# A change to a kernel

A Trainium2 kernel in raw Bass. Each change is traced through the code before it is run; then its result is given, and at the end why.

## The inputs

From the reference program:

~~~python
D_MODEL = 1024
BATCH = 1
SEQ = 512
DEPTH = 2
DEC_BATCH = 8
DEC_SEQ = 1
PAST_LEN = 4096
PAGE_SIZE = 128
N_EVEN = (DEPTH + 1) // 2
N_ODD = DEPTH // 2
D_PLE = 256
EPS = 1e-6
CONV_W = 4
D_A = 512
N_BLK_A = 8
BW_A = D_A // N_BLK_A
LRU_C = 8.0
H_B = 8
HD_B = 64
D_B = H_B * HD_B
R_W = 64
R_A = 64
R_G = 128
D_BPROJ = 3 * D_B + R_W + R_A + R_G
GN_EPS_B = 64e-5
IN_AB = 2 * D_A + D_BPROJ
H_C = 8
P_C = 64
D_C = H_C * P_C
G_C = 2
HG_C = H_C // G_C
N_C = 128
D_XBC = D_C + 2 * G_C * N_C
CHUNK_C = 64
H_D = 4
DK_D = 64
DV_D = 128
K_D = H_D * DK_D
V_D = H_D * DV_D
R_ALPHA = 16
GATE_NORM = 16.0
CHUNK_D = 32
IN_CD = D_C + D_XBC + H_C + 2 * K_D + 2 * V_D + R_ALPHA
D_FF = 2816
N_EXP = 8
TOP_K = 2
D_FF_E = 1408
kernel_name = 'hybrid_rglru_rwkv7_ssd_gla_step'
~~~

The reference program's inputs, by name, type and shape:

~~~text
x_prompt: float32 [1, 512, 1024]
x_sample: float32 [8, 1, 1024]
p_prompt: float32 [2, 1, 512, 256]
p_sample: float32 [2, 8, 1, 256]
state_lru_conv: float32 [1, 8, 3, 512]
state_lru_h: float32 [1, 8, 512]
state_rwkv_shift: float32 [1, 8, 1792]
state_rwkv_wkv: float32 [1, 8, 8, 64, 64]
state_ssd_conv: float32 [1, 8, 3, 1024]
state_ssd: float32 [1, 8, 8, 64, 128]
state_gla: float32 [1, 8, 4, 64, 128]
norm_mix: float32 [2, 1024]
norm_ffn: float32 [2, 1024]
norm_ple: float32 [2, 1024]
w_ple_gate: float32 [2, 1024, 1024]
w_ple_proj: float32 [2, 256, 1024]
norm_final: float32 [1024]
w_in_ab: float32 [1, 1024, 2816]
w_out_ab: float32 [1, 1024, 1024]
lru_conv_w: float32 [1, 4, 512]
lru_conv_b: float32 [1, 512]
lru_w_r: float32 [1, 8, 64, 64]
lru_b_r: float32 [1, 512]
lru_w_i: float32 [1, 8, 64, 64]
lru_b_i: float32 [1, 512]
lru_lambda: float32 [1, 512]
rwkv_mu: float32 [1, 1792]
rwkv_w0: float32 [1, 512]
rwkv_w2: float32 [1, 64, 512]
rwkv_a0: float32 [1, 512]
rwkv_a2: float32 [1, 64, 512]
rwkv_g2: float32 [1, 128, 512]
rwkv_k_k: float32 [1, 512]
rwkv_k_a: float32 [1, 512]
rwkv_r_k: float32 [1, 8, 64]
rwkv_ln_w: float32 [1, 512]
rwkv_ln_b: float32 [1, 512]
ffn_w_gate: float32 [1, 1024, 2816]
ffn_w_up: float32 [1, 1024, 2816]
ffn_w_down: float32 [1, 2816, 1024]
w_in_cd: float32 [1, 1024, 3096]
w_out_cd: float32 [1, 1024, 1024]
ssd_conv_w: float32 [1, 4, 1024]
ssd_conv_b: float32 [1, 1024]
ssd_dt_bias: float32 [1, 8]
ssd_a_log: float32 [1, 8]
ssd_d: float32 [1, 8]
ssd_norm_w: float32 [1, 512]
gla_alpha_up: float32 [1, 16, 256]
gla_alpha_b: float32 [1, 256]
gla_norm_w: float32 [1, 128]
moe_router: float32 [1, 1024, 8]
moe_w_gate: float32 [1, 8, 1024, 1408]
moe_w_up: float32 [1, 8, 1024, 1408]
moe_w_down: float32 [1, 8, 1408, 1024]
~~~

## The kernel

This version passes the check below. Parts that the changes do not touch are left out, as marked.

~~~python
from contextlib import ExitStack
import numpy as np
import concourse.bass as bass
from concourse import mybir
F32 = mybir.dt.float32
ALU = mybir.AluOpType
ACT = mybir.ActivationFunctionType
AX = mybir.AxisListType
P = 128
SEQ = 512
NS = 8
T = SEQ + NS
HALF = T // 2
D = 1024
KD = D // P
# ... lines 16 to 18 left out
KF, KE = FF // P, FFE // P
PAD = 547
SAMP = 3 + SEQ
SHW = 532
C0 = float(np.exp(-0.5))
RING = 6
# ... lines 25 to 34 left out
AB_TILES = [("xa", i) for i in range(4)] + [("x", 12), ("x", 13)] + [("x", i) for i in (4, 5, 6, 7)] \
    + [("x", i) for i in (0, 1, 2, 3)] + [("x", i) for i in (8, 9, 10, 11)] + [("ga", i) for i in range(4)]
NAB = len(AB_TILES)
NCD = 25
Q_AB = 0
Q_OUT0 = Q_AB + NAB
Q_GU = Q_OUT0 + KD
Q_DN = Q_GU + 2 * KF
# ... lines 43 to 46 left out
Q_MOE = Q_PP + 2
PER_E = 2 * KE + KD
# ... lines 49 to 57 left out
        self.sem, self.count, self.base = sem, 0, 0
    def on(self, ins, by=1):
        ins.then_inc(self.sem, by)
        self.count += by
        return ins
    def add(self, n):
        self.count += n
    def at(self, n):
        return self.base + n
# ... lines 67 to 69 left out
    def __call__(self, ins, signal=None):
# ... lines 71 to 74 left out
def build_program(nc, i, o):
    with ExitStack() as ctx:
# ... lines 77 to 79 left out
        def signal(name):
            s = Signal(ctx.enter_context(nc.semaphore(name)))
            signals.append(s)
            return s
# ... lines 84 to 89 left out
        A, B, C = sb("proj", 13796), sb("wide", KF * T), sb("temps", 4 * T + 4 * 548)
# ... lines 91 to 94 left out
        Dm = sb("phase", 3500)
# ... lines 96 to 106 left out
        slab_used = signal("slab_used")
# ... lines 108 to 112 left out
        def slot(q):
            return ring[:, (q % RING) * SLAB:(q % RING + 1) * SLAB]
        def load_slab(sp, q, src, k=None):
            cols = src.shape[-1]
            if k is None:
                if q >= RING:
                    sp.wait_ge(slab_used.sem, q - RING + 1)
            else:
                turn, per = k
                sp.wait_ge(slab_used.sem, q - RING + 1 + per * turn)
# ... lines 123 to 125 left out
            else:
                ins.then_inc(slab_in[q % RING].sem, 16)
        def wait_slab(e, q, k=None):
            n = 16 * (q // RING + 1)
            if k is not None:
                turn, per = k
                n = n + (16 * (per // RING)) * turn
            e.wait_ge(slab_in[q % RING].sem, n)
        def product(pe, dst, slab, kt, rhs, first=True, last=True, width=P, k0=0):
# ... lines 135 to 140 left out
        sq_done, sq_added, norm_sum, norm_root, u_ready = map(signal, (
# ... lines 142 to 171 left out
        def first_product(pe, dst, slab, width=P):
            for n, a in enumerate((0, HALF)):
                for k in range(KD):
                    pe.wait_ge(u_ready.sem, u_ready.at(KD * n + k + 1))
# ... lines 176 to 181 left out
                def _(act):
                    for m in range(KD):
                        square(act, m)
                @block.vector
                def _(dve):
                    for m in range(1, KD):
                        add_square(dve, m)
# ... lines 189 to 193 left out
            def _(sp):
                for n in range(2):
                    resid_in.on(sp.dma_start(h3[:, 4 * n:4 * n + 4, :], i["x"][:, 4 * n:4 * n + 4, :]), 16)
                sp.wait_ge(resid_in.sem, resid_in.count)
                for q in range(RING):
                    load_slab(sp, q, ab_src(q))
            @block.scalar
            def _(act):
                loaded.on(act.dma_start(const[:, :], i["consts"]), 16)
                loaded.on(act.dma_start(vec[:, :], i["vecs"]), 16)
                loaded.on(act.dma_start(Dm[:, 0:2560], i["ph_ab"]), 16)
                loaded.on(act.dma_start(stage[:, 0:240], i["st_ab"]), 16)
                act.wait_ge(resid_in.sem, resid_in.count)
                for m in range(KD):
                    square(act, m)
                act.wait_ge(loaded.sem, loaded.count)
            @block.vector
            def _(dve):
                S = Serial(dve, dve_step)
                S(dve.memset(small[:, 0:1], EPS))
                S(dve.memset(small[:, 1:2], GN_EPS))
                S(dve.memset(small[:, 2:3], 1.0))
                for m in range(1, KD):
                    add_square(dve, m)
# ... lines 218 to 231 left out
        ga = lambda t: A[:, 4 * PAD + t * T:4 * PAD + (t + 1) * T]
# ... lines 233 to 273 left out
        with nc.Block() as block:
            @block.sync
            def _(sp):
                for q in range(RING, NAB):
                    load_slab(sp, q, ab_src(q))
                for q in range(RING):
                    load_slab(sp, Q_OUT0 + q, i["w_out_ab"][q * P:(q + 1) * P, :])
# ... lines 281 to 307 left out
            def _(pe):
                norm_pe(pe)
                for m in range(NAB):
# ... lines 311 to 327 left out
                    if m in (11, 13, 15, 17):
# ... lines 329 to 334 left out
                        for n, (p0, dst) in enumerate(((0, pt(2)), (64, pt(3)))):
# ... lines 336 to 349 left out
            def _(act):
# ... lines 351 to 355 left out
                for m in range(NAB):
                    kind, n = AB_TILES[m]
                    act.wait_ge(slab_used.sem, Q_AB + m + 1)
# ... lines 359 to 368 left out
                    else:
                        evac.on(act.activation(ga(n), src, ACT.Gelu_apprx_tanh))
# ... lines 371 to 408 left out
            def _(dve):
# ... lines 410 to 442 left out
                def shift(n, s=None):
                    x, d = xr(n), td
                    dve.wait_ge(evac.sem, evac.at(1 + AB_TILES.index(("x", n))))
                    S(dve.tensor_tensor(d[:, 0:528], x[:, 0:528], x[:, 1:529], ALU.subtract))
# ... lines 447 to 456 left out
                for t in range(4):
# ... lines 458 to 462 left out
                    S(dve.tensor_tensor(tm(1)[:, 0:SEQ], tm(0)[:, 0:SEQ], sg(t)[:, 0:SEQ], ALU.subtract), cs_ready)
# ... lines 464 to 490 left out
                for t in range(4):
                    dve.wait_ge(evac.sem, evac.at(19 + t))
                    S(dve.tensor_tensor(ga(t), ga(t), ha(t), ALU.mult))
# ... lines 494 to 498 left out
        rwmask, level = Dm[:, 0:192], lambda l: Dm[:, 192 + 64 * l:256 + 64 * l]
        upper, i64, neg64 = Dm[:, 576:640], Dm[:, 640:704], Dm[:, 704:768]
# ... lines 501 to 508 left out
        Qs = Dm[:, 2560:2816].rearrange("p (t q) -> p t q", t=4)
        Zs = [Dm[:, 2816 + 256 * n:3072 + 256 * n].rearrange("p (t q) -> p t q", t=4) for n in range(2)]
        yr = A[:, X0:X0 + 4 * SHW].rearrange("p (t c) -> p t c", t=4)
# ... lines 512 to 517 left out
        g = {n: signal("rw_" + n) for n in names}
# ... lines 519 to 541 left out
        with nc.Block() as block:
            @block.sync
            def _(sp):
                loaded.on(sp.dma_start(Dm[:, 0:768], i["ph_rw"]), 16)
            @block.gpsimd
            def _(pool):
                pool.wait_ge(loaded.sem, loaded.count)
                for s in range(4):
                    w(pool, "al_ready", s + 1)
                    for l in range(5):
                        for cc in range(2):
                            n = slice(4 * cc, 4 * cc + 4)
                            if s or l:
                                w(pool, "g_mm", nth(s, l, cc) - 2)
                            g["next_o"].on(pool.tensor_tensor(OO[:, n], AL[s % 2][:, n], spread(level(l + 1), 4, 1), ALU.mult))
            @block.tensor
            def _(pe):
# ... lines 559 to 584 left out
                def keys(s, cc):
# ... lines 586 to 589 left out
                    for t in range(4):
                        for hh in range(2):
                            for n, unit in enumerate((neg64, i64)):
# ... lines 593 to 722 left out
            def _(act):
# ... lines 724 to 731 left out
                def y_copy(c, half):
                    w(act, "z_sum", 2 * c + half + 1)
                    g["y_read"].on(act.activation(yr[:, 2 * half:2 * half + 2, 64 * c:64 * c + 64], two(y_psum(half)), ACT.Copy))
# ... lines 735 to 769 left out
            def _(dve):
# ... lines 771 to 777 left out
                def first_d(s):
                    S(dve.tensor_tensor(OT, AL[s % 2], spread(level(0), 8, 1), ALU.mult))
                    S(dve.tensor_tensor(DD[s % 2], spread(i64, 8, 1), OT, ALU.subtract))
                def first_e(s):
                    if s >= 2:
                        w(dve, "p_mm", 4 * s - 4)
                    S(dve.tensor_tensor(EE[s % 2], spread(i64, 8, 1), EO, ALU.subtract), g["ee_ready"])
                def update(s, l, cc):
                    n = slice(4 * cc, 4 * cc + 4)
                    w(dve, "eg_mm", nth(s, l, cc))
                    if l < 4:
                        S(dve.tensor_tensor(DD[s % 2][:, n], DD[s % 2][:, n], heads(d_psum(cc)), ALU.subtract))
                    S(dve.tensor_tensor(EE[s % 2][:, n], EE[s % 2][:, n], heads(e_psum(cc)), ALU.subtract), g["de_read"])
# ... lines 791 to 860 left out
        dg_ready, bc_mm, bc_read, st_in, norm_a, norm_b = map(signal, (
            "dg_ready", "bc_mm", "bc_read", "st_in", "norm_a", "norm_b"))
        mean_mm, var_mm, g_mm, sq_ready, root_ready, cent, g_read = map(signal, (
            "mean_mm", "var_mm", "g_mm", "sq_ready", "root_ready", "cent", "g_read"))
        scaled = signal("scaled")
# ... lines 866 to 868 left out
        ysm, ysq = Dm[:, 2560:2592], Dm[:, 2592:2624]
        tb_ = lambda ap: ap.rearrange("p (t b) -> p t b", t=4)
        xk4 = A[:, X0 + 4 * SHW:X0 + 8 * SHW].rearrange("p (t c) -> p t c", c=SHW)
        with nc.Block() as block:
            @block.sync
            def _(sp):
                st_in.on(sp.dma_start(S0, i["s_rw"]), 16)
                stored.on(sp.dma_start(o["wkv_p"], Dm[:, 3072:3328]), 16)
                stored.on(sp.dma_start(o["ab_small"], stage[:, 240:510]), 16)
                sp.wait_ge(dve_step.sem, dve_step.at(1))
                stored.on(sp.dma_start(o["wkv_s"], S1), 16)
                sp.wait_ge(stored.sem, stored.count)
            @block.tensor
            def _(pe):
# ... lines 883 to 890 left out
                def mean(t):
                    mean_mm.on(pe.matmul(gn_bank(t), blk, yr[:, t, 0:SEQ], start=True, stop=True))
# ... lines 893 to 920 left out
            def _(act):
                for t in range(4):
                    act.wait_ge(cent.sem, cent.at(t + 1))
                    sq_ready.on(act.activation(sqr(t), yr[:, t, 0:SEQ], ACT.Square))
# ... lines 925 to 935 left out
            def _(pool):
                S = Serial(pool, pool_step)
                for n, kind in enumerate((SKK, SD, SBB, SK, SR)):
# ... lines 939 to 942 left out
                for t in range(4):
                    y = yr[:, t, 0:SEQ]
# ... lines 945 to 950 left out
            def _(dve):
# ... lines 952 to 957 left out
                def center(t):
                    dve.wait_ge(mean_mm.sem, mean_mm.at(t + 1))
                    S(dve.scalar_tensor_tensor(out=yr[:, t, 0:SEQ], in0=gn_bank(t), scalar=-1.0 / 64,
                                               in1=yr[:, t, 0:SEQ], op0=ALU.mult, op1=ALU.add), cent)
                def scale(t):
                    dve.wait_ge(root_ready.sem, root_ready.at(t + 1))
                    S(dve.reciprocal(sqr(t), sqr(t)))
                    S(dve.tensor_tensor(yr[:, t, 0:SEQ], yr[:, t, 0:SEQ], sqr(t), ALU.mult), scaled)
# ... lines 966 to 982 left out
                S(dve.tensor_tensor(S1, S1, T1, ALU.subtract))
# ... lines 984 to 1008 left out
                S(dve.tensor_tensor(yr[:, :, SEQ:T], tb_(ysm), tb_(ps[1][:, 512:544]), ALU.mult))
        end_of_block()
        silu_done, hid_done = signal("silu_done"), signal("hid_done")
        emb_in = signal("emb_in")
        tmp2 = lambda n: C[:, (n % 2) * T:(n % 2) * T + T]
        hid = lambda k: B[:, k * T:(k + 1) * T]
        def slab_rows(name, n):
            return i[name][bass.ds(n * P, P), :]
# ... lines 1017 to 1029 stand in the diff
                        wait_slab(pe, q0 + m)
                        if m >= 4:
                            pe.wait_ge(evac.sem, evac.at(m - 3))
                        slab_used.on(product(pe, pt(m), slot(q0 + m), KD, rhs))
                @block.vector
                def _(dve):
                    for m in range(KD):
                        dve.wait_ge(slab_used.sem, q0 + m + 1)
                        evac.on(dve.tensor_tensor(h3[:, m, :], pt(m), h3[:, m, :], ALU.add))
                        if m >= 2:
                            add_square(dve, m - 1)
                    add_square(dve, KD - 1)
                @block.scalar
                def _(act):
                    for m in range(KD):
                        act.wait_ge(evac.sem, evac.at(m + 1))
                        square(act, m)
            squares_counted()
# ... lines 1048 to 1055 stand in the diff
        def sub_product(pe, x, name, lhs, kt, rhs):
# ... lines 1057 to 1070 stand in the diff
            S(dve.tensor_tensor(t3, b22, b12, ALU.subtract), signals[2])
            S(dve.tensor_tensor(b12, b21, t2, ALU.subtract), signals[3])
        def ffn_block(gain):
            PAIRS, KH, KU = KF // 2, KF // 2, KD // 2
            NX = 2 * PAIRS
            block3 = lambda col, k: A[:, col:col + k * HALF].rearrange("p (k t) -> p k t", t=HALF)
            tu = [block3(n * KU * HALF, KU) for n in range(3)]
            TD = 3 * KU * HALF
            tdn = [block3(TD + n * KH * HALF, KH) for n in range(3)]
            FREE = TD + 3 * KH * HALF
            SW = [Dm[:, 0:2 * D], A[:, FREE:FREE + 2 * D]]
            sums = lambda x, n: SW[x % 2][:, 512 * n:512 * (n + 1)]
            dsums = lambda n: Dm[:, SLAB * n:SLAB * (n + 1)] if n < 2 else u_sb[:, SLAB * (n - 2):SLAB * (n - 1)]
            p1 = lambda x: C[:, 2 * T + (x % 2) * HALF:2 * T + (x % 2 + 1) * HALF]
            p16 = lambda x: C[:, 3 * T + (x % 2) * HALF:3 * T + (x % 2 + 1) * HALF]
            gate = lambda j, n: C[:, (2 * j + n) * HALF:(2 * j + n + 1) * HALF]
# ... lines 1087 to 1093 stand in the diff
                if key[1] not in ("P3", "P4"):
                    counted += 1
                    nth[key] = counted
            down_mm = lambda d, n: counted + 4 * d + 1 + PRODUCTS.index(n)
            READ = {"P2": 1, "P6": 2, "P5": 5, "P7": 4, "P3": 6, "P4": 7}
            with nc.Block() as block:
                @block.sync
                def _(sp):
                    for n in range(RING, 2 * NX):
                        load_slab(sp, Q_GU + n, slab_rows("w_gu", n))
                    for n in range(2 * KD):
                        load_slab(sp, Q_DN + n, slab_rows("w_dn", n))
# ... lines 1106 to 1119 stand in the diff
                            wait_slab(pool, q + n)
                        pool.wait_ge(slab_used.sem, q - 1 if d else q)
                        weight_sums(pool, dsums, *[slot(q + n)[:, 0:SLAB] for n in range(4)])
                @block.tensor
                def _(pe):
                    norm_pe(pe)
                    lo, hi = u3[:, 0:KU], u3[:, KU:KD]
                    for x, name in order:
                        q = Q_GU + 2 * x
                        if name == "P1":
                            wait_slab(pe, q)
                            if x >= 2:
                                pe.wait_ge(sub_read.sem, sub_read.at(7 * (x - 1)))
                            for k in range(KU):
                                if x == 0:
                                    pe.wait_ge(u_ready.sem, u_ready.at(k + 1))
                                mm = pe.matmul(sub_psum(x, name), slot(q)[:, k * P:(k + 1) * P], lo[:, k, halves[0]],
                                               start=k == 0, stop=k == KU - 1)
                            sub_mm.on(mm)
                        elif name == "P2":
                            if x:
                                pe.wait_ge(p1_copied.sem, p1_copied.at(x))
                            for k in range(KU):
                                if x == 0:
                                    pe.wait_ge(u_ready.sem, u_ready.at(KU + k + 1))
                                mm = pe.matmul(sub_psum(x, name), slot(q)[:, 512 + k * P:512 + (k + 1) * P], hi[:, k, halves[0]],
                                               start=k == 0, stop=k == KU - 1)
                            sub_mm.on(mm)
                        elif name == "P6":
                            if x:
# ... lines 1150 to 1170 stand in the diff
                            if x:
                                pe.wait_ge(sub_read.sem, sub_read.at(7 * (x - 1) + READ["P3"]))
                            else:
# ... lines 1174 to 1180 stand in the diff
                        if d >= 2:
                            pe.wait_ge(evac.sem, evac.at(2 * d - 2))
                        else:
# ... lines 1184 to 1195 stand in the diff
                        sub_mm.on(sub_product(pe, x, "P6", dsums(1), KH, lambda k: tdn[1][:, k]))
                        pe.wait_ge(sub_read.sem, free("P6"))
                        sub_mm.on(sub_product(pe, x, "P5", dsums(0), KH, lambda k: tdn[0][:, k]))
                        pe.wait_ge(sub_read.sem, free("P5"))
                        pe.wait_ge(sum_ready.sem, sum_ready.at(s0 + 3))
                        slab_used.on(sub_product(pe, x, "P7", dsums(2), KH, lambda k: tdn[2][:, k]))
                        pe.wait_ge(sum_ready.sem, sum_ready.at(s0 + 4))
                        slab_used.on(sub_product(pe, x, "P3", dsums(3), KH, lambda k: hid(KH + k)[:, halves[1]]), 2)
# ... lines 1204 to 1206 left out
                        else:
                            pe.wait_ge(sub_read.sem, free("P3"))
                        slab_used.on(sub_product(pe, x, "P4", slot(q + 3), KH, lambda k: hid(k)[:, halves[1]]))
                @block.scalar
                def _(act):
                    norm_act(act)
                    for x in range(NX):
                        m = x // 2
                        act.wait_ge(sub_mm.sem, sub_mm.at(nth[x, "P1"]))
                        p1_copied.on(act.activation(p1(x), sub_psum(x, "P1"), ACT.Copy))
                        if x % 2:
                            for j, n, read in ((0, 0, 1), (1, 1, 5), (0, 1, 6), (1, 0, 7)):
                                act.wait_ge(sub_read.sem, sub_read.at(7 * (x - 1) + read))
                                silu_done.on(act.activation(gate(j, n), gate(j, n), ACT.Silu))
                    for d in range(KU):
                        act.wait_ge(sub_mm.sem, sub_mm.at(down_mm(d, "P1")))
                        p1_copied.on(act.activation(dp1(d), sub_psum(NX + d, "P1"), ACT.Copy))
# ... lines 1224 to 1231 left out
                def _(dve):
                    S = Serial(dve, dve_step)
                    norm_dve(dve, gain)
                    dve.wait_ge(u_ready.sem, u_ready.at(2 * KD))
                    lo, hi = u3[:, 0:KU], u3[:, KU:KD]
                    token_diffs(dve, S, lo[:, :, halves[0]], lo[:, :, halves[1]], hi[:, :, halves[0]], hi[:, :, halves[1]],
                                *tu, [diff_ready] * 4)
                    for x in range(NX):
                        m, q = x // 2, Q_GU + 2 * x
                        dst = (lambda j, n: hid(m + KH * j)[:, halves[n]]) if x % 2 else gate
# ... lines 1242 to 1248 stand in the diff
                        S(dve.tensor_tensor(dst(0, 1), of("P5"), p16(x), ALU.add), sub_read)
# ... lines 1250 to 1265 stand in the diff
                        to = lambda j, n: h3[:, 2 * d + j, halves[n]]
                        dve.wait_ge(p1_copied.sem, p1_copied.at(NX + d + 1))
                        S(dve.tensor_tensor(to(0, 0), dp1(d), to(0, 0), ALU.add))
                        dve.wait_ge(sub_mm.sem, sub_mm.at(down_mm(d, "P2")))
                        S(dve.tensor_tensor(to(0, 0), of("P2"), to(0, 0), ALU.add), sub_read)
                        dve.wait_ge(sub_mm.sem, sub_mm.at(down_mm(d, "P6")))
                        S(dve.tensor_tensor(dp16, of("P6"), dp1(d), ALU.add), sub_read)
# ... lines 1273 to 1276 left out
                        dve.wait_ge(sub_mm.sem, sub_mm.at(down_mm(d, "P5")))
                        S(dve.tensor_tensor(dp165, of("P5"), dp16, ALU.add), sub_read)
                        S(dve.tensor_tensor(to(0, 1), dp165, to(0, 1), ALU.add))
                        dve.wait_ge(slab_used.sem, q + 1)
                        S(dve.tensor_tensor(dp167, of("P7"), dp16, ALU.add), sub_read)
                        S(dve.tensor_tensor(dp1675, of("P5"), dp167, ALU.add), sub_read)
                        S(dve.tensor_tensor(to(1, 1), dp1675, to(1, 1), ALU.add))
                        S(dve.tensor_tensor(to(1, 0), dp167, to(1, 0), ALU.add))
                        dve.wait_ge(slab_used.sem, q + 3)
                        S(dve.tensor_tensor(to(0, 1), of("P3"), to(0, 1), ALU.add), evac)
                        dve.wait_ge(slab_used.sem, q + 4)
                        S(dve.tensor_tensor(to(1, 0), of("P4"), to(1, 0), ALU.add), evac)
# ... lines 1289 to 1294 left out
        def ple_block(q0, layer, nxt, gain, ahead=False):
            emb = A[:, 0:2 * T].rearrange("p (k t) -> p k t", t=T)
            with nc.Block() as block:
                @block.sync
                def _(sp):
                    for m in range(RING, KD):
                        load_slab(sp, q0 + m, slab_rows(f"w_ple{layer}", m))
                    if nxt:
                        prefetch(sp, q0 + KD, nxt)
                @block.gpsimd
                def _(pool):
                    if not ahead:
                        emb_in.on(pool.dma_start(emb, i["p"][layer]), 16)
                @block.tensor
                def _(pe):
                    def project(m):
                        return product(pe, pt(2 * (m % 2) + 1), slot(q0 + m)[:, KD * P:], 2, lambda k: emb[:, k, :])
                    norm_pe(pe)
                    if not ahead:
                        pe.wait_ge(emb_in.sem, emb_in.at(16))
                        for m in range(2):
                            wait_slab(pe, q0 + m)
                            project(m)
                    for m in range(KD):
                        wait_slab(pe, q0 + m)
# ... lines 1320 to 1323 left out
                        slab_used.on(product(pe, pt(2 * (m % 2)), slot(q0 + m), KD, lambda k: u3[:, k, :]) if m
                                     else first_product(pe, pt(0), slot(q0)))
                @block.scalar
                def _(act):
                    norm_act(act)
                    for m in range(KD + 1):
                        if m < KD:
                            act.wait_ge(slab_used.sem, q0 + m + 1)
                            if m >= 2:
                                act.wait_ge(evac.sem, evac.at(m - 1))
                            silu_done.on(act.activation(tmp2(m), pt(2 * (m % 2)), ACT.Sigmoid))
                        if m:
                            act.wait_ge(evac.sem, evac.at(m))
                            square(act, m - 1)
                @block.vector
                def _(dve):
                    norm_dve(dve, gain)
                    S = Serial(dve, dve_step)
                    for m in range(KD):
                        dve.wait_ge(silu_done.sem, silu_done.at(m + 1))
                        S(dve.tensor_tensor(tmp2(m), tmp2(m), projected(m) if ahead else pt(2 * (m % 2) + 1), ALU.mult))
                        evac.on(dve.tensor_tensor(h3[:, m, :], tmp2(m), h3[:, m, :], ALU.add))
                        if m >= 2:
                            add_square(dve, m - 1)
# ... lines 1348 to 1354 stand in the diff
        qt = lambda t: A[:, G0 + t * T:G0 + (t + 1) * T]
        kt = lambda t: A[:, G0 + (2 + t) * T:G0 + (3 + t) * T]
        vt = lambda t: A[:, G0 + (4 + t) * T:G0 + (5 + t) * T]
        zt = lambda t: A[:, G0 + (8 + t) * T:G0 + (9 + t) * T]
        gt = lambda t: A[:, G0 + (12 + t) * T:G0 + (13 + t) * T]
        sm = A[:, G0 + 16 * T:G0 + 17 * T]
        KN = lambda t: C[:, t * SEQ:(t + 1) * SEQ]
# ... lines 1362 to 1365 left out
        for name, width in (("sel8", 1024), ("selp", 512), ("last", P), ("ssdmask", P), ("glamask", P),
                            ("reset128", SEQ), ("reset32", SEQ), ("alpha", 256), ("router", 64), ("reset8", 40), ("iota", P), ("index", 1), ("before", NEXP), ("plan", 2 * NEXP)):
            parts[name] = Dm[:, col8:col8 + width]
# ... lines 1369 to 1379 left out
        conv_done, dt_exp, dt_ready = map(signal, ("conv_done", "dt_exp", "dt_ready"))
        al_mm, al_log, al_read, cs2_ready, ex2_ready, gla_read = map(signal, (
            "al_mm", "al_log", "al_read", "cs2_ready", "ex2_ready", "gla_read"))
        with nc.Block() as block:
            @block.sync
            def _(sp):
                loaded.on(sp.dma_start(Dm[:, 0:col8], i["ph_cd"]), 16)
                loaded.on(sp.dma_start(stage[:, 0:192], i["st_cd"]), 16)
                for m in range(RING, NCD):
                    load_slab(sp, Q_CD + m, slab_rows("w_in_cd", m))
                prefetch(sp, Q_OUT1, "w_out_cd")
            @block.gpsimd
            def _(pool):
                S = Serial(pool, pool_step)
                xa8 = A[:, 0:8 * PAD].rearrange("p (t c) -> p t c", t=8)
                S(pool.memset(xa8[:, :, 0:3], 0.0))
                pool.wait_ge(loaded.sem, loaded.count)
                for t in range(8):
                    S(pool.tensor_copy(xa8[:, t, SAMP:PAD].rearrange("p (b k) -> p b k", k=4)[:, :, 0:3], s_hist[:, t]))
                    S(pool.tensor_copy(o2_convs[:, t, :, 0:2], s_hist[:, t, :, 1:3]))
                setup_done.on(pool.memset(small[:, 3:4], 0.0))
            @block.tensor
            def _(pe):
                norm_pe(pe)
                for m in range(NCD):
# ... lines 1405 to 1407 left out
                    slab_used.on(product(pe, pt(m % 2), slot(Q_CD + m), KD, lambda k: u3[:, k, :]) if m
                                 else first_product(pe, pt(0), slot(Q_CD), width=48))
# ... lines 1410 to 1419 left out
            def _(act):
# ... lines 1421 to 1424 left out
                for m in range(NCD):
                    act.wait_ge(slab_used.sem, Q_CD + m + 1)
# ... lines 1427 to 1462 left out
            def _(dve):
# ... lines 1464 to 1483 left out
                def decay(t):
# ... lines 1485 to 1487 left out
                    S(dve.tensor_tensor(la, tq(3)[:, 0:T], la, ALU.subtract))
                    S(dve.tensor_tensor_scan(cs, parts["reset32"], la[:, 0:SEQ], 0.0, ALU.mult, ALU.add))
                    c32 = cs.rearrange("p (c q) -> p c q", q=32)
                    S(dve.tensor_tensor(to_end.rearrange("p (c q) -> p c q", q=32),
                                        c32[:, :, 31:32].broadcast_to([P, 16, 32]), c32, ALU.subtract), cs2_ready)
# ... lines 1493 to 1521 left out
        q = {n: signal("ssd_" + n) for n in names}
# ... lines 1523 to 1579 left out
        with nc.Block() as block:
            @block.sync
            def _(sp):
                st_in.on(sp.dma_start(SS, i["s_ssd"]), 16)
                stored.on(sp.dma_start(o["cd_small"], stage[:, 192:408]), 16)
                wq(sp, "s_up", NC)
                stored.on(sp.dma_start(o["ssd_p"], B[:, 6144 + 3 * 512:8192]), 16)
                sp.wait_ge(norm_a.sem, norm_a.at(1))
                stored.on(sp.dma_start(o["ssd_s"], SS), 16)
                sp.wait_ge(stored.sem, stored.count)
            @block.tensor
            def _(pe):
                for n, src in enumerate((cum, dtr)):
# ... lines 1593 to 1617 left out
                for n, src in enumerate((las8, dtr[:, SEQ:T])):
# ... lines 1619 to 1651 left out
            def _(pool):
                S = Serial(pool, pool_step)
                ssd_diagonals(pool, S, 0)
                wq(pool, "smp_cp", 1)
                S(pool.tensor_tensor(dtx, dts, x_smp, ALU.mult))
                pool.wait_ge(st_in.sem, st_in.count)
                for b in range(2):
                    half = SS[:, 2048 * b:2048 * b + 2048].rearrange("p (b t n) -> p b t n", b=4, t=4)
                    S(pool.tensor_tensor(half, half, las[:, :, 4 * b:4 * b + 4].rearrange("p t b -> p b t").unsqueeze(3)
                                         .broadcast_to([P, 4, 4, P]), ALU.mult), decayed if b else None)
                pool.wait_ge(bc_mm.sem, bc_mm.at(1))
                ssd_diagonals(pool, S, 1)
# ... lines 1664 to 1689 left out
            def _(dve):
# ... lines 1691 to 1697 left out
                S(dve.tensor_tensor(wend, cend, cumT, ALU.subtract), q["wx"])
# ... lines 1699 to 1710 left out
                for n in range(9):
                    if n < 8:
# ... lines 1713 to 1717 left out
                        for c in range(NC):
                            ins = dve.scalar_tensor_tensor(
                                out=SG2(n)[:, c * P:(c + 1) * P], in0=bank[:, c * P:(c + 1) * P],
                                scalar=cumT[:, 8 * c + n:8 * c + n + 1], in1=parts["ssdmask"], op0=ALU.subtract, op1=ALU.min)
# ... lines 1722 to 1745 left out
            def _(sp):
                st_in.on(sp.dma_start(u_sb[:, 0:2048], i["s_gla"]), 16)
# ... lines 1748 to 1794 left out
            def _(act):
                for c in range(NC):
                    act.wait_ge(v_tr.sem, v_tr.at(c + 1))
                    v_cp.on(act.activation(B[:, 512 * c:512 * c + 512], bank(c), ACT.Copy))
                for n in range(4):
                    act.wait_ge(yz.sem, yz.at(n + 1))
                    ysq.on(act.activation(SQ(n), xa(n)[:, 0:T], ACT.Square))
                for h in range(4):
                    if h == 2:
                        act.wait_ge(ysum.sem, ysum.at(1))
                        yroot.on(act.activation(ROOT, pt(3), ACT.Sqrt, bias=small[:, 0:1], scale=1.0 / 512))
                    act.wait_ge(o_mm.sem, o_mm.at(h + 1))
                    act_step.on(act.activation(vt(h)[:, 0:SEQ], bank(O_BANK[h]), ACT.Copy))
# ... lines 1808 to 1847 left out
            def _(sp):
                for t in range(2):
                    stored.on(sp.dma_start(o["gla_p"][:, t * P:(t + 1) * P], GS[:, t, 15, :]), 16)
                sp.wait_ge(dve_step.sem, dve_step.at(1))
                stored.on(sp.dma_start(o["gla_s"], SG), 16)
                sp.wait_ge(stored.sem, stored.count)
# ... lines 1854 to 1879 left out
            def _(act):
                for h in range(4):
                    ysq.on(act.activation(SQH(h), vt(h)[:, 0:SEQ], ACT.Square))
                for h in range(4):
                    act.wait_ge(ysum.sem, ysum.at(h + 1))
                    yroot.on(act.activation(SQH(h), bank(6 + h % 2), ACT.Sqrt, bias=small[:, 0:1], scale=1.0 / P))
                act.wait_ge(os_ready.sem, os_ready.at(1))
                ysq.on(act.activation(osq, osm, ACT.Square))
                act.wait_ge(ysum.sem, ysum.at(5))
                yroot.on(act.activation(osq, bank(0)[:, 0:32], ACT.Sqrt, bias=small[:, 0:1], scale=1.0 / P))
# ... lines 1890 to 1925 left out
            def _(pool):
                for h in range(4):
                    pool.wait_ge(o_scaled.sem, o_scaled.at(h + 1))
                    pool_step.on(pool.tensor_tensor(vt(h)[:, 0:SEQ], vt(h)[:, 0:SEQ], gt(h)[:, 0:SEQ], ALU.mult))
        end_of_block()
        out_block(Q_OUT1, "w_out_cd", lambda k: xa(k)[:, 0:T] if k < 4 else vt(k - 4), "w_pp1", 2)
# ... lines 1932 to 1959 left out
        pp_mm, pp_cp = signal("pp_mm"), signal("pp_cp")
        yr_cp, sent, picked = signal("rest_cp"), signal("sent"), [signal(f"picked{tt}") for tt in range(NT)]
        with nc.Block() as block:
            @block.tensor
            def _(pe):
                norm_pe(pe)
                for tt in range(NT):
                    for k in range(KD):
                        if tt in (0, 2):
                            pe.wait_ge(u_ready.sem, u_ready.at(KD * (tt // 2) + k + 1))
# ... lines 1970 to 1983 left out
                for n, src in enumerate((first1, first2)):
# ... lines 1985 to 1997 left out
                for n, row in enumerate((R0, R1)):
# ... lines 1999 to 2004 left out
                for m in range(KD):
# ... lines 2006 to 2008 left out
                    mm = product(pe, pt(1 + m % 3), slot(Q_PP + m // 4)[:, 2 * P * (m % 4):2 * P * (m % 4 + 1)], 2,
                                 lambda k: emb1[:, k, :])
                    (slab_used if m % 4 == 3 else pp_mm).on(mm)
            @block.scalar
            def _(act):
# ... lines 2014 to 2021 left out
                for m in range(KD):
                    if m % 4 == 3:
                        act.wait_ge(slab_used.sem, Q_PP + m // 4 + 1)
# ... lines 2025 to 2091 left out
            def _(pool):
                emb_in.on(pool.dma_start(emb1, i["p"][1]), 16)
                pool.wait_ge(pos_ready.sem, pos_ready.at(1))
                pool.wait_ge(u_cp.sem, u_cp.at(NT))
                for tt in range(NT):
                    w = tile_w(tt)
                    for n in range(2):
                        sent.on(pool.indirect_dma_start(
                            out=slots_hbm, out_offset=bass.IndirectOffsetOnAxis(slot_of[0:w, 5 * n + tt:5 * n + tt + 1], 0),
                            in_=U_TOK(tt)[0:w, :], in_offset=None), 16)
                pool.wait_ge(sent.sem, sent.count)
# ... lines 2103 to 2112 left out
        def transfers(j, k):
            done = sum(moved(n) for n in range(j))
# ... lines 2115 to 2152 left out
        with nc.Block() as block:
            @block.sync
            def _(sp):
# ... lines 2156 to 2167 left out
                with sp.Fori(0, MAXS) as k:
                    with sp.If(k < used):
                        weights(NEXP, k)
                    with sp.Else():
                        sp.wait_ge(slab_used.sem, Q_MOE + PER_E * NEXP + PER_E * k)
# ... lines 2173 to 2175 left out
            def _(pe):
                def expert(j, k):
                    w = width(j)
                    q0, turn = Q_MOE + PER_E * j, None if k is None else (k, PER_E)
# ... lines 2180 to 2188 left out
                    for m in range(KE):
                        if m >= 2:
                            pe.wait_ge(hid_done.sem, hid_done.at(m - 1) + count(KE, j, k))
                        elif m == 1 and j:
                            pe.wait_ge(yr_cp.sem, yr_cp.at(rests(j)))
                        for s in range(2):
                            wait_slab(pe, q0 + 2 * m + s, turn)
# ... lines 2196 to 2200 left out
                            mm.then_inc(slab_used.sem, 1)
                    for m in range(KD):
                        wait_slab(pe, q0 + 2 * KE + m, turn)
                        if m >= 2:
                            pe.wait_ge(yt_cp.sem, yt_cp.at(m - 1) + count(KD, j, k))
                        for f in range(KE):
                            if m == 0 and f in (0, KE - 1):
                                pe.wait_ge(hid_done.sem, hid_done.at(KE - 1 if f == 0 else KE) + count(KE, j, k))
                            mm = pe.matmul(yt_psum(w, m), slot(q0 + 2 * KE + m)[:, f * P:(f + 1) * P], HK(w, f),
                                           start=f == 0, stop=f == KE - 1)
                        mm.then_inc(slab_used.sem, 1)
# ... lines 2212 to 2240 left out
            def _(act):
                def expert(j, k):
                    w = width(j)
                    for m in range(KE):
                        act.wait_ge(slab_used.sem, Q_MOE + 2 * m + 1 + count(PER_E, j, k))
                        if m != 1 and (m or j):
                            act.wait_ge(hid_done.sem, hid_done.at(max(m - 1, 0)) + count(KE, j, k))
                        act.activation(TMPH(w, m), hid_psum(w, m, 0), ACT.Silu).then_inc(silu_done.sem, 1)
# ... lines 2249 to 2272 left out
            def _(dve):
# ... lines 2274 to 2281 left out
                def expert(j, k):
                    w = width(j)
                    for m in range(KE):
                        dve.wait_ge(silu_done.sem, silu_done.at(m + 1) + count(KE, j, k))
                        dve.wait_ge(slab_used.sem, Q_MOE + 2 * m + 2 + count(PER_E, j, k))
                        dve.tensor_tensor(HK(w, m), TMPH(w, m), hid_psum(w, m, 1), ALU.mult).then_inc(hid_done.sem, 1)
                    for m in range(KD):
                        dve.wait_ge(slab_used.sem, Q_MOE + 2 * KE + m + 1 + count(PER_E, j, k))
# ... lines 2290 to 2312 left out
            def _(pool):
                pool.wait_ge(y_out.sem, y_out.at(transfers(NBLK, None)))
                for tt in range(NT):
                    w = tile_w(tt)
                    for n in range(2):
                        picked[tt].on(pool.indirect_dma_start(
                            out=PICKED(n, tt)[0:w, :], out_offset=None, in_=slots_hbm,
                            in_offset=bass.IndirectOffsetOnAxis(slot_of[0:w, 5 * n + tt:5 * n + tt + 1], 0)), 16)
# ... lines 2321 to 2333 left out
        with nc.Block() as block:
            @block.sync
            def _(sp):
                for n in range(4):
                    sp.wait_ge(u_ready.sem, u_ready.at(KD + 2 * n + 2))
                    stored.on(sp.dma_start(o["y"][:, 2 * T * n:2 * T * (n + 1)], u_sb[:, 2 * T * n:2 * T * (n + 1)]), 16)
                sp.wait_ge(stored.sem, stored.count)
            @block.tensor
            def _(pe):
                norm_pe(pe)
            @block.scalar
            def _(act):
                norm_act(act)
            @block.vector
            def _(dve):
                norm_dve(dve, "norm_final")
# ... lines 2350 to 2394 left out
def pack(x):
# ... lines 2396 to 2428 left out
    order = [n if k == "xa" else 4 + n if k == "ga" else 8 + n for k, n in AB_TILES]
# ... lines 2430 to 2496 left out
~~~

## The check

Each version is built for the chip and then run in the instruction-level simulator with its race detector on. The run must end, and the outputs must be finite and agree with the reference within bounds. A version can fail by a data race, a semaphore race, a deadlock, NaN or inf, wrong values, a read of memory that it has not written, or a refusal by the build. The simulator fills memory that was never written with NaN and refuses most reads of bytes that still belong to an earlier tile.

## Change 1, to the kernel above

~~~diff
--- before.py
+++ after.py
@@ -1017,13 +1017,31 @@
         def prefetch(sp, q0, name, count=RING):
             for q in range(count):
                 load_slab(sp, q0 + q, slab_rows(name, q))
-        def out_block(q0, name, rhs, nxt, count=RING):
+        sum_ready = signal("sum_ready")
+        def weight_sums(pool, out, a11, a12, a21, a22):
+            ready = sum_ready.count
+            sum_ready.on(pool.tensor_tensor(out(0), a21, a22, ALU.add))
+            pool.wait_ge(sum_ready.sem, ready + 1)
+            sum_ready.on(pool.tensor_tensor(out(1), out(0), a11, ALU.subtract))
+            sum_ready.on(pool.tensor_tensor(out(2), a11, a21, ALU.subtract))
+            pool.wait_ge(sum_ready.sem, ready + 2)
+            sum_ready.on(pool.tensor_tensor(out(3), a12, out(1), ALU.subtract))
+        def pair_sums(pool, x, out):
+            w1, w2 = slot(Q_GU + 2 * x), slot(Q_GU + 2 * x + 1)
+            wait_slab(pool, Q_GU + 2 * x)
+            wait_slab(pool, Q_GU + 2 * x + 1)
+            weight_sums(pool, out, w1[:, 0:512], w1[:, 512:D], w2[:, 0:512], w2[:, 512:D])
+        def out_block(q0, name, rhs, nxt, count=RING, first_sums=False):
             with nc.Block() as block:
                 @block.sync
                 def _(sp):
                     for m in range(RING, KD):
                         load_slab(sp, q0 + m, slab_rows(name, m))
                     prefetch(sp, q0 + KD, nxt, count)
+                if first_sums:
+                    @block.gpsimd
+                    def _(pool):
+                        pair_sums(pool, 0, lambda n: Dm[:, 512 * n:512 * (n + 1)])
                 @block.tensor
                 def _(pe):
                     for m in range(KD):
@@ -1048,8 +1066,8 @@
             end_of_block()
         halves = (slice(0, HALF), slice(HALF, T))
         PRODUCTS = ("P1", "P2", "P6", "P5", "P7", "P3", "P4")
-        sum_ready, diff_ready, sub_mm, p1_copied, sub_read = map(signal, (
-            "sum_ready", "diff_ready", "sub_mm", "p1_copied", "sub_read"))
+        diff_ready, sub_mm, p1_copied, sub_read, hid_first = map(signal, (
+            "diff_ready", "sub_mm", "p1_copied", "sub_read", "hid_first"))
         def sub_psum(x, name):
             n = (7 * x + PRODUCTS.index(name)) % 8
             return ps[n // 2][:, 512 * (n % 2):512 * (n % 2) + HALF]
@@ -1057,14 +1075,6 @@
             for k in range(kt):
                 mm = pe.matmul(sub_psum(x, name), lhs[:, k * P:(k + 1) * P], rhs(k), start=k == 0, stop=k == kt - 1)
             return mm
-        def weight_sums(pool, out, a11, a12, a21, a22):
-            ready = sum_ready.count
-            sum_ready.on(pool.tensor_tensor(out(0), a21, a22, ALU.add))
-            pool.wait_ge(sum_ready.sem, ready + 1)
-            sum_ready.on(pool.tensor_tensor(out(1), out(0), a11, ALU.subtract))
-            sum_ready.on(pool.tensor_tensor(out(2), a11, a21, ALU.subtract))
-            pool.wait_ge(sum_ready.sem, ready + 2)
-            sum_ready.on(pool.tensor_tensor(out(3), a12, out(1), ALU.subtract))
         def token_diffs(dve, S, b11, b12, b21, b22, t1, t2, t3, signals):
             S(dve.tensor_tensor(t1, b12, b11, ALU.subtract), signals[0])
             S(dve.tensor_tensor(t2, b22, t1, ALU.subtract), signals[1])
@@ -1087,7 +1097,8 @@
             dp1 = lambda d: A[:, FREE + (d % 2) * HALF:FREE + (d % 2 + 1) * HALF]
             dp16, dp167, dp165, dp1675 = [A[:, FREE + (2 + n) * HALF:FREE + (3 + n) * HALF] for n in range(4)]
             late = PRODUCTS[2:]
-            order = [(0, "P1"), (0, "P2"), (1, "P1"), (1, "P2")] + [(x, n) for x in (0, 1) for n in late] \
+            order = [(0, "P1"), (0, "P2"), (1, "P1"), (1, "P2")] \
+                + [(0, n) for n in ("P3", "P5", "P6", "P7", "P4")] + [(1, n) for n in late] \
                 + [(x, n) for x in range(2, NX) for n in PRODUCTS]
             nth, counted = {}, 0
             for key in order:
@@ -1106,14 +1117,11 @@
                     prefetch(sp, Q_PLE0, "w_ple0")
                 @block.gpsimd
                 def _(pool):
-                    for x in range(NX):
-                        q = Q_GU + 2 * x
-                        wait_slab(pool, q)
-                        wait_slab(pool, q + 1)
+                    pool.wait_ge(u_ready.sem, u_ready.at(2 * KD))
+                    for x in range(1, NX):
                         if x >= 2:
-                            pool.wait_ge(slab_used.sem, Q_GU + 2 * (x - 2) + 1)
-                        w1, w2 = slot(q), slot(q + 1)
-                        weight_sums(pool, lambda n: sums(x, n), w1[:, 0:512], w1[:, 512:D], w2[:, 0:512], w2[:, 512:D])
+                            pool.wait_ge(slab_used.sem, Q_GU + 2 * (x - 2) + (2 if x == 2 else 1))
+                        pair_sums(pool, x, lambda n: sums(x, n))
                     for d in range(KU):
                         q = Q_DN + 4 * d
                         for n in range(4):
@@ -1150,21 +1158,29 @@
                                 pe.wait_ge(sub_read.sem, sub_read.at(7 * (x - 1) + READ["P2"]))
                             else:
                                 pe.wait_ge(diff_ready.sem, diff_ready.at(2))
-                            pe.wait_ge(sum_ready.sem, sum_ready.at(4 * x + 2))
+                            if x:
+                                pe.wait_ge(sum_ready.sem, sum_ready.at(4 * x - 2))
                             sub_mm.on(sub_product(pe, x, name, sums(x, 1), KU, lambda k: tu[1][:, k]))
                         elif name == "P5":
                             if x:
                                 pe.wait_ge(sub_read.sem, sub_read.at(7 * (x - 1) + READ["P6"]))
+                                pe.wait_ge(sum_ready.sem, sum_ready.at(4 * x - 3))
+                            else:
+                                pe.wait_ge(diff_ready.sem, diff_ready.at(1))
                             sub_mm.on(sub_product(pe, x, name, sums(x, 0), KU, lambda k: tu[0][:, k]))
                         elif name == "P7":
                             if x:
                                 pe.wait_ge(sub_read.sem, sub_read.at(7 * (x - 1) + READ["P5"]))
                             else:
                                 pe.wait_ge(diff_ready.sem, diff_ready.at(3))
-                            pe.wait_ge(sum_ready.sem, sum_ready.at(4 * x + 3))
+                            if x:
+                                pe.wait_ge(sum_ready.sem, sum_ready.at(4 * x - 1))
                             sub_mm.on(sub_product(pe, x, name, sums(x, 2), KU, lambda k: tu[2][:, k]))
                         elif name == "P3":
-                            pe.wait_ge(sum_ready.sem, sum_ready.at(4 * x + 4))
+                            if x == 0:
+                                pe.wait_ge(u_ready.sem, u_ready.at(2 * KD))
+                            if x:
+                                pe.wait_ge(sum_ready.sem, sum_ready.at(4 * x))
                             slab_used.on(sub_product(pe, x, name, sums(x, 3), KU, lambda k: hi[:, k, halves[1]]))
                         else:
                             wait_slab(pe, q + 1)
@@ -1174,7 +1190,7 @@
                                 pe.wait_ge(diff_ready.sem, diff_ready.at(4))
                             slab_used.on(sub_product(pe, x, name, slot(q + 1)[:, 512:D], KU, lambda k: lo[:, k, halves[1]]))
                     for d in range(KU):
-                        q, x, s0 = Q_DN + 4 * d, NX + d, 4 * NX + 4 * d
+                        q, x, s0 = Q_DN + 4 * d, NX + d, 4 * NX + 4 * d - 4
                         free = (lambda n: sub_read.at(7 * (NX - 1) + READ[n])) if d == 0 else \
                             (lambda n: sub_read.at(7 * NX + 5 * (d - 1) + {"P2": 1, "P6": 2, "P5": 5}[n]))
                         wait_slab(pe, q)
@@ -1184,12 +1200,14 @@
                             pe.wait_ge(sub_read.sem, sub_read.at(7 * (NX - 1 + d)))
                         for k in range(KH):
                             if d == 0:
-                                pe.wait_ge(hid_done.sem, hid_done.at(k + 1))
+                                pe.wait_ge(hid_first.sem, hid_first.at(k + 1))
                             mm = pe.matmul(sub_psum(x, "P1"), slot(q)[:, k * P:(k + 1) * P], hid(k)[:, halves[0]],
                                            start=k == 0, stop=k == KH - 1)
                         sub_mm.on(mm)
                         wait_slab(pe, q + 1)
                         pe.wait_ge(p1_copied.sem, p1_copied.at(x))
+                        if d == 0:
+                            pe.wait_ge(hid_done.sem, hid_done.at(KH))
                         sub_mm.on(sub_product(pe, x, "P2", slot(q + 1), KH, lambda k: hid(KH + k)[:, halves[0]]))
                         pe.wait_ge(sub_read.sem, free("P2"))
                         pe.wait_ge(sum_ready.sem, sum_ready.at(s0 + 2))
@@ -1242,7 +1260,12 @@
                         of = lambda name: sub_psum(x, name)
                         dve.wait_ge(p1_copied.sem, p1_copied.at(x + 1))
                         dve.wait_ge(sub_mm.sem, sub_mm.at(nth[x, "P2"]))
+                        def gated(k, j, n, done=None):
+                            if x % 2:
+                                dve.wait_ge(silu_done.sem, silu_done.at(4 * m + k + 1))
+                                S(dve.tensor_tensor(dst(j, n), dst(j, n), gate(j, n), ALU.mult), done)
                         S(dve.tensor_tensor(dst(0, 0), of("P2"), p1(x), ALU.add), sub_read)
+                        gated(0, 0, 0, hid_first)
                         dve.wait_ge(sub_mm.sem, sub_mm.at(nth[x, "P6"]))
                         S(dve.tensor_tensor(p16(x), of("P6"), p1(x), ALU.add), sub_read)
                         dve.wait_ge(sub_mm.sem, sub_mm.at(nth[x, "P5"]))
@@ -1250,16 +1273,20 @@
                         dve.wait_ge(sub_mm.sem, sub_mm.at(nth[x, "P7"]))
                         S(dve.tensor_tensor(dst(1, 0), of("P7"), p16(x), ALU.add), sub_read)
                         S(dve.tensor_tensor(dst(1, 1), of("P5"), dst(1, 0), ALU.add), sub_read)
+                        gated(1, 1, 1)
                         dve.wait_ge(slab_used.sem, q + 1)
                         S(dve.tensor_tensor(dst(0, 1), of("P3"), dst(0, 1), ALU.add), sub_read)
+                        gated(2, 0, 1)
+                        if x % 2:
+                            t1, t2, t3 = [t[:, m] for t in tdn]
+                            S(dve.tensor_tensor(t1, dst(0, 1), dst(0, 0), ALU.subtract))
+                            S(dve.tensor_tensor(t2, dst(1, 1), t1, ALU.subtract))
+                            S(dve.tensor_tensor(t3, dst(1, 1), dst(0, 1), ALU.subtract))
                         dve.wait_ge(slab_used.sem, q + 2)
                         S(dve.tensor_tensor(dst(1, 0), of("P4"), dst(1, 0), ALU.add), sub_read)
+                        gated(3, 1, 0)
                         if x % 2:
-                            for k, (j, n) in enumerate(((0, 0), (1, 1), (0, 1), (1, 0))):
-                                dve.wait_ge(silu_done.sem, silu_done.at(4 * m + k + 1))
-                                S(dve.tensor_tensor(dst(j, n), dst(j, n), gate(j, n), ALU.mult))
-                            token_diffs(dve, S, dst(0, 0), dst(0, 1), dst(1, 0), dst(1, 1), *[t[:, m] for t in tdn],
-                                        [None, None, None, hid_done])
+                            S(dve.tensor_tensor(dst(0, 1), dst(1, 0), t2, ALU.subtract), hid_done)
                     for d in range(KU):
                         q = Q_DN + 4 * d
                         of = lambda name: sub_psum(NX + d, name)
@@ -1348,7 +1375,7 @@
                     add_square(dve, KD - 1)
             squares_counted()
             end_of_block()
-        out_block(Q_OUT0, "w_out_ab", lambda k: ga(k) if k < 4 else yr[:, k - 4, 0:T], "w_gu")
+        out_block(Q_OUT0, "w_out_ab", lambda k: ga(k) if k < 4 else yr[:, k - 4, 0:T], "w_gu", first_sums=True)
         ffn_block("norm_ffn0")
         ple_block(Q_PLE0, 0, "w_in_cd", "norm_ple0")
         G0 = 8 * PAD
~~~

### Trace

1. The hunks, in order.
   - (a) `sum_ready` and `weight_sums` move above `out_block`. `pair_sums` is new. `out_block` gains `first_sums`, a gpsimd body that writes `Dm[:, 0:2048]` from the slots of Q_GU and Q_GU+1.
   - (b) The signal list drops `sum_ready` and gains `hid_first`.
   - (c) The old `weight_sums` is removed.
   - (d) `order` for x=0 becomes P1, P2, then (after x=1's P1 and P2) P3, P5, P6, P7, P4.
   - (e) The pool loop starts at x=1, after a wait on `u_ready`, with a changed `slab_used` wait.
   - (f) PE waits on `sum_ready` shift by 4. New `diff_ready` and `u_ready` waits appear for x=0.
   - (g) `s0` drops by 4. Down P1 waits `hid_first`, and P2 waits `hid_done`.
   - (h) DVE gating is split into `gated`, and the token differences are written out inline.
   - (i) The call for Q_OUT0 passes `first_sums=True`.

2. Hunk (a), destination. Is `Dm[:, 0:2048]` free during the out block? The out products read `ga(k)` and `yr`, both in A. The state store from `Dm[:, 3072:3328]` was waited on by `sp.wait_ge(stored.sem, stored.count)`, and it lies elsewhere. The block also runs `square` and `add_square`, whose buffers are not printed. In the first block the DMA into `Dm[:, 0:2560]` is issued before `square(act, m)`, and its `loaded` wait comes only after the squares. Square temporaries inside that range would therefore race in the passing version, so they lie elsewhere. The address matches the reader: `SW[0] = Dm[:, 0:2 * D]`, with `sums(0, n)` at 512n.

3. Hunk (a), source. Who writes the slots? `prefetch(sp, q0 + KD, nxt, count)` loads Q_GU onward, since `Q_GU = Q_OUT0 + KD`. `pair_sums` calls `wait_slab` on both slabs, with absolute counts. The load of Q_GU waits for `slab_used` to reach Q_GU-5, which only PE's out products supply, so there is no cycle with the pool. The next loads into these slots, Q_GU+6 and Q_GU+7, are issued in the ffn block. Both operands and the output are in SBUF, legal for GpSimd, and the operations are elementwise, so no Q7 core needs another core's partitions.

4. Does the block boundary order the pool's sums before PE's x=0 reads, now that their semaphore wait is gone? The body of the boundary code is not printed. Elsewhere the last pool instructions before the Q_OUT1 block write `vt(h)` with `pool_step`, and `out_block` on PE reads `vt(k - 4)` with only slab waits (plus `evac`) printed. That is the same pool-to-PE dependency across the same kind of boundary, so the boundary must cover completion.

5. Counts of `sum_ready`. The out block adds 4. `at(n)` is `base + n`, and the use of `at` from block to block shows the base moved at the boundary. `weight_sums` itself waits on absolute `count`, so it is right either way. In the ffn block, x=1 gives increments 1 to 4:
   - P5 uses out(0) and waits 4x-3 = 1.
   - P6 uses out(1) and waits 4x-2 = 2.
   - P7 uses out(2) and waits 3; P3 uses out(3) and waits 4.
   - At x=21 the last increment is 84 = 4·22-4, and `s0` for d=0 is 84. Its P6 then waits 86.

   All agree.

6. Hunk (d), counts of `sub_mm`. x0P1=1, x0P2=2, x1P1=3, x1P2=4, x0P5=5, x0P6=6, x0P7=7, x1P6=8, x1P5=9, x1P7=10. PE issues in exactly this order. DVE at x=0 waits for P6 (6), then P5 (5), which is met already. `slab_used` still rises as x0P3, x0P4, x1P3, x1P4, so `q + 1` and `q + 2` still name P3 and P4.

7. Banks. `sub_psum` depends on `PRODUCTS.index`, not on issue order: x=0 uses banks 0 to 6 and x=1 uses 7, 0 to 5. x1P6 takes bank 1 and waits `READ["P2"]`=1. x1P5 takes bank 2 and waits 2. x1P7 takes bank 3 and waits 5, the second read of P5. x1P3 takes bank 4, whose read 4 is below that 5. x1P4 takes bank 5 and waits 6. x0P3 now writes bank 5 early; could the norm still be reading it? P3 waits `u_ready.at(2 * KD)`, which is the finished normalisation.

8. Operands at x=0. P3 reads hi on halves[1], which `token_diffs` only reads. P5 needs `tu[0]`, signalled first, and waits `diff_ready.at(1)`. P6 waits 2, P7 waits 3 and P4 waits 4 for the rewritten `b12`. P3 frees slot Q_GU earlier; its other readers are P1 and P2, earlier on PE, and the sums, done a block before. The Trainium skill's TensorE page says matmuls complete in program order, so P3's increment covers them. For x≥1 P3 still waits all four sums.

9. Hunk (e). SW[0] is reused at x=2. With the new order, sums(0) is last read by P7, after P3, so `Q_GU+1` would be too early. The code waits Q_GU+2, which is P4, after P7. For x=3 the wait is Q_GU+3, x=1's P3, its last sums reader. The same holds to x=21. Can the `u_ready` wait hang? x=1's sums are needed only by PE's x=1 late products, behind x=0's, and DVE itself waits the same `u_ready` value. The norm has PE, ACT and DVE bodies only. No cycle appears.

10. Hunk (h), order of values. For odd x, dst(0,0) is final after P2 and is gated first. dst(1,1) is P5+dst(1,0), final at read 5, and dst(1,0) is untouched by that gating. dst(0,1) is final after P3, and dst(1,0) after P4. The silu order (0,0), (1,1), (0,1), (1,0) matches k = 0, 1, 2, 3, and the wait is 4m+k+1. `token_diffs` computed t1=b12-b11, t2=b22-t1, t3=b22-b12, b12=b21-t2; the inline lines give the same, with t1 to t3 before dst(1,0) is needed. `sub_read` still gets seven increments per x, since `gated` uses `hid_first` or the default.

11. Could DVE now wait for a silu that waits for DVE? At x=1, ACT needs `sub_mm` for x1P1 and `sub_read` 1, 5, 6, 7 of x=0, all issued by DVE before x=1. No cycle arises. The next even x overwrites `gate` only after DVE has performed all four multiplications.

12. Hunk (g). Down P1 at d=0 reads `hid(k)[:, halves[0]]`, which is dst(0,0) of m=k. `hid_first.at(k + 1)` is the (k+1)-th such increment, and its operand is never rewritten later. P2 reads dst(1,0) and waits `hid_done.at(KH)` = 11, after the final gating. P6, P5, P7, P3 and P4 follow on PE, so tdn, dst(1,1) and the rewritten dst(0,1) are covered.

13. Does the earlier down P1 hit a live bank or buffer? Its bank is 154 mod 8 = 2, last held by x=20's P4, covered by `sub_read.at(7 * 21)`. x=21 uses banks 3 to 7, 0 and 1. ACT then writes `dp1(0)` at A[FREE], which is SW[1], last read by x=21's P3; PE is in order, so the `sub_mm` increment of down P1 follows it. FREE = 3120+8580 = 11700, and 11700+2048 = 13748 is below 13796, as before.

14. One extra semaphore is created; the total cannot be formed from the printed lines. The body of `Serial` is left out too, but `gated` and the inline differences use it in its two existing forms, with and without a signal.

15. No fault was found. The riskiest access is PE's x=0 read of `sums(0, n)` with no semaphore; it rests on the block boundary, shown to cover pool completion by `vt`. Next is the reuse of SW[0], closed by `(2 if x == 2 else 1)`. The forecast is a pass.

Verdict before the run: it passes the check (chance of passing: 91 in 100).

### Result

The version passed the check. It also gave the right result on a Trainium2 chip.

## Why change 1 passed

A near version failed with a data race:

~~~text
RaceCondition: Single-core race (core 0)
WRITE(phase) without proper synchronization with prior op READ(phase) which is PE instruction #2431, but this WRITE is only synchronized with PE instructions through #2430.
Prior Instruction I-5154 :  PE Matmult wait:S[diff_ready]>=1 out=[dt.float32@ps1_set+512:[[1024, 128], [1, 260]]] in=[dt.float32@proj_set:[[13796, 128], [1, 260]], dt.float32@phase_set:[[3500, 128], [1, 128]]] start_tensor_calc=True stop_tensor_calc=False tile_size=(128, 128) tile_position=(0, 0) 
[cut]
~~~

From that version to this one:

~~~diff
--- before.py
+++ after.py
@@ -1121,5 +1121,5 @@
                     for x in range(1, NX):
                         if x >= 2:
-                            pool.wait_ge(slab_used.sem, Q_GU + 2 * (x - 2) + 1)
+                            pool.wait_ge(slab_used.sem, Q_GU + 2 * (x - 2) + (2 if x == 2 else 1))
                         pair_sums(pool, x, lambda n: sums(x, n))
                     for d in range(KU):
~~~

The most fragile place is the reuse of `SW[0]`, `Dm[:, 0:2 * D]`. The Pool rewrites it for x=2 while PE may still be reading x=0's sums. Before the change, x=0 ran P6, P5, P7, P3, P4, so the increment to Q_GU+1, made by P3, followed every reader of `sums(0, n)`. The old wait `Q_GU + 2 * (x - 2) + 1` was therefore enough.

The new order is P3, P5, P6, P7, P4. P3's increment now precedes three readers, and the first that follows all of them is P4's, which takes `slab_used` to Q_GU+2. The line `(2 if x == 2 else 1)` waits for that one. From x=1 on, P3 is again the last reader of the sums.

The near version kept the old wait. Its message shows a prior matmul with `diff_ready` >= 1 on `ps1_set+512` reading columns 0 to 127 of `phase`. That is the first matmul of x=0's P5 on `sums(0, 0)`. The unnamed write is likely the Pool's `out(0)` for x=2, ordered only through PE #2430, likely P3's last matmul.

The deciding rule comes from the code, and the message confirms it: the awaited increment must come from an instruction at or after the last reader. The Trainium skill's TensorE page supports this, since matmuls complete in program order.

The trace in hindsight. The forecast was right. Step 9 decided it: it saw that P7 is the last reader of `sums(0, n)`, that Q_GU+1 "would be too early", and that Q_GU+2 is P4. The near version's race is exactly that case.

The recount gives NX = 22, 84 sums in the ffn block before the down part, a P6 wait of 86, bank 154 mod 8 = 2, and 11700 + 2048 = 13748.

Step 4 rested on the left-out boundary code and step 2 on unprinted square buffers; both were inferred from passing lines. Step 14 left the semaphore total and `Serial` open. The pass settles those doubts for the simulator, and the chip run gave the right result.

To carry over. When one iteration's products are reordered, find the new last reader of each shared buffer and check that every semaphore count guarding its reuse comes from an instruction at or after that reader. Here one iteration needed a different count from the others.
